# A change to a kernel

A Trainium2 kernel in raw Bass. Each change is traced through the code before it is run; then its result is given, and at the end why.

## The inputs

From the reference program:

~~~python
D_MODEL = 1024
BATCH = 1
SEQ = 256
DEPTH = 2
N_MIXERS = 2
N_A_LAYERS = (DEPTH + N_MIXERS - 1) // N_MIXERS
N_B_LAYERS = DEPTH // N_MIXERS
ATTN_HEAD_DIM = 128
ATTN_HEADS = D_MODEL // ATTN_HEAD_DIM
MOBA_BLOCK = 256
MOBA_TOPK = 3
Q_CHUNK = 128
ROPE_THETA = 10000.0
SSM_EXPAND = 2
SSM_D_INNER = SSM_EXPAND * D_MODEL
SSM_HEAD_DIM = 64
SSM_HEADS = SSM_D_INNER // SSM_HEAD_DIM
SSM_GROUPS = 8
SSM_HEADS_PER_GROUP = SSM_HEADS // SSM_GROUPS
SSM_STATE = 128
SSM_CONV = 4
SSM_CHUNK = 128
SSM_CONV_DIM = SSM_D_INNER + 2 * SSM_GROUPS * SSM_STATE
SSM_IN_DIM = SSM_D_INNER + SSM_CONV_DIM + SSM_HEADS
D_FF = 2816
EPS = 1e-6
DEPTH_2 = 1
HG_HEADS = 8
HG_DK = 128
HG_DV = D_MODEL // HG_HEADS
HG_CHUNK = 64
RET_HEADS = 8
RET_DV = D_MODEL // RET_HEADS
RET_DK = RET_DV // 2
RET_CHUNK = 128
ROPE_BASE = 10000.0
HG_Q = HG_HEADS * HG_DK
HG_V = HG_HEADS * HG_DV
RET_Q = RET_HEADS * RET_DK
RET_V = RET_HEADS * RET_DV
D_IN = sum(SPLITS)
_drawn_inputs = setup_inputs
def setup_inputs(seed=0):
    out = dict(first_inputs(seed))
    for name, value in second_inputs(seed + 1).items():
        if name != "x":
            out[name + "_2"] = value
    return out
def setup_inputs(seed=0):
    import zlib
    import numpy as np
    out = dict(_drawn_inputs(seed))
    spreads = {}
    factors = {'attn_q_norm': 4.641,
     'attn_k_norm': 5.414,
     'ssm_conv_b': 3.041,
     'norm_g_2': 6.492,
     'b_ada_2': 6.115,
     'hg_lb_logits_2': 8.0,
     'hg_norm_g_2': 8.0,
     'ret_norm_g_2': 8.0}
    for name, (base, spread) in spreads.items():
        noise = np.random.default_rng([zlib.crc32(name.encode()), seed]).standard_normal(out[name].shape)
        drawn = base * np.exp(spread * noise) if base else spread * noise
        out[name] = __import__('jax').numpy.asarray(drawn.astype(out[name].dtype))
    for name, factor in factors.items():
        out[name] = (out[name] * factor).astype(out[name].dtype)
    return out
~~~

## The kernel

This version passes the check below. Parts that the changes do not touch are left out, as marked.

~~~python
from contextlib import ExitStack
import numpy as np
import concourse.bass as bass
from concourse import mybir
F32 = mybir.dt.float32
R32 = mybir.dt.float32r
I32 = mybir.dt.int32
U32 = mybir.dt.uint32
ALU = mybir.AluOpType
ACT = mybir.ActivationFunctionType
X_AXIS = mybir.AxisListType.X
P = 128
SEQ = 256
TT = SEQ // P
D = 1024
KD = D // P
# ... lines 17 to 26 left out
GROUPS = 8
# ... lines 28 to 40 left out
SLOTS = 3
# ... lines 42 to 48 left out
ROUND = 1.5 * 2.0 ** 23
def first_constants():
    i = np.arange(P)
    ident = np.eye(P)
    causal = np.where(i[None, :] <= i[:, None], 0.0, MASKED)
    runsum = (i[:, None] <= i[None, :]) * 1.0
    freq = np.broadcast_to(10000.0 ** (-np.arange(HALF) / HALF), (P, HALF))
    head = i[:, None]
    group_of_head = (head // HPG == np.arange(GROUPS)) * 1.0
    head_in_group = (head % HPG == np.arange(HPG)) * 1.0
    return np.concatenate([ident, causal, causal.T, runsum, np.ones((P, P)), freq, group_of_head, head_in_group],
                          1).astype(np.float32)
FIRST = {"ident": (0, P), "causal": (P, P), "causal_t": (2 * P, P), "runsum": (3 * P, P), "ones": (4 * P, P),
         "freq": (5 * P, HALF), "group_of_head": (5 * P + HALF, GROUPS), "head_in_group": (5 * P + HALF + GROUPS, HPG)}
FIRST_W = 5 * P + HALF + GROUPS + HPG
def second_constants():
    i = np.arange(P)
    s, t = i[:, None], i[None, :]
    own = i[:, None] // HG_C * HG_C + np.arange(HG_C)[None, :]
    masks = [s == own]
    for level in range(1, LEVELS + 1):
        b, h = 2 ** level, 2 ** (level - 1)
        masks.append((s // b == own // b) & (s % b < h) & (own % b >= h))
    masks = np.concatenate([m * 1.0 for m in masks], 1)
    gamma = np.log(1.0 - 2.0 ** (-5.0 - np.arange(RH)))
    rel = t - s
    decay = np.concatenate([np.where(rel >= 0, np.exp(g * np.maximum(rel, 0)), 0.0) * RDK ** -0.5 for g in gamma], 1)
    xi = np.concatenate([np.exp(gamma[2 * j + (i[:, None] >= RDK)] * (t + 1.0)) for j in range(RH // 2)], 1)
    zeta = np.exp(gamma[None, :] * (P - 1.0 - i[:, None])) * RDK ** -0.5
    inv = 1.0 / (10000.0 ** np.linspace(0.0, 1.0, RHALF))
    ang = np.arange(SEQ)[:, None] * inv.astype(np.float32).astype(np.float64)[None, :]
    cos = np.cos(ang).reshape(TT, P, RHALF).transpose(1, 0, 2).reshape(P, TT * RHALF)
    sin = np.sin(ang).reshape(TT, P, RHALF).transpose(1, 0, 2).reshape(P, TT * RHALF)
    keep = np.broadcast_to((np.arange(SEQ) % HG_C != 0) * 1.0, (P, SEQ))
    return np.concatenate([masks, decay, xi, zeta, cos, sin, keep], 1).astype(np.float32)
SECOND, _at = {}, 0
for _name, _w in (("levels", (LEVELS + 1) * HG_C), ("decay", RH * P), ("xi", RH // 2 * P), ("zeta", RH),
                  ("cos", TT * RHALF), ("sin", TT * RHALF), ("keep", SEQ)):
    SECOND[_name] = (_at, _w)
    _at += _w
SECOND_W = _at
ROWS, _at = {}, 0
for _name, _n in (("ffn1_norm", 16), ("mix_norm", 16), ("ffn2_norm", 16), ("norm_g_2", 8), ("ssm_norm", 16),
                  ("ssm_conv_b", 32), ("c_2", 8), ("hg_lb_logits_2", 16)):
    ROWS[_name] = (_at, _n)
    _at += _n
assert _at == P
# ... lines 96 to 101 stand in the diff
    FIRST_UNIT[_name] = UNITS
    UNITS += _n
def place(unit, step=0, per=0):
    return unit + per * step, unit % SLOTS, unit // SLOTS + per // SLOTS * step
def build(nc, w, out):
    with ExitStack() as ctx:
        sems = {}
        def sem(name):
            if name not in sems:
                sems[name] = ctx.enter_context(nc.semaphore(name))
            return sems[name]
        counts = {}
        def in_order(engine, name):
            def order(*instructions):
                for i in instructions:
                    i.then_inc(sem(name), 1)
# ... lines 118 to 124 stand in the diff
            assert offset + size <= nc.sbuf_usable_end, (name, offset + size - nc.sbuf_usable_end)
            return t, offset + -(-size // 64) * 64
        def keep(name, shape, dt=F32):
            t, top[0] = at(top[0], name, shape, dt)
            return t
        def region(start):
            end = [start]
            def take(name, shape, dt=F32):
                t, end[0] = at(end[0], name, shape, dt)
                return t
            return take, end
        x = keep("x", [P, TT, D])
        hT = keep("hT", [P, KD, 2, SEQ], R32)
        hT_hi, hT_lo = hT[:, :, 0, :], hT[:, :, 1, :]
        raw = keep("raw", [P, SLOTS, UNIT])
        w_hi = keep("w_hi", [P, SLOTS, UNIT], R32)
        w_lo = keep("w_lo", [P, SLOTS, UNIT], R32)
        ffn_tiles = top[0]
        silu_g = keep("silu_g", [P, TT, FC])
        hid = keep("hid", [P, TT, FC])
        hidT_hi = keep("hidT_hi", [P, 2, SEQ], R32)
        hidT_lo = keep("hidT_lo", [P, 2, SEQ], R32)
        const1 = keep("const1", [P, FIRST_W])
        cols = keep("cols", [P, P])
        taps = keep("taps", [P, P])
        sumsq = keep("sumsq", [P, 2, TT])
        meansq = keep("meansq", [P, TT])
        rstd = keep("rstd", [P, TT])
        half_rstd_and_use = keep("half_rstd_and_use", [P, TT + 1])
        half_rstd, table_use = half_rstd_and_use[:, 0:TT], half_rstd_and_use[:, TT:TT + 1]
        neg_half = keep("neg_half", [P, 2 * SH])
        gate2 = keep("gate2", [P, D])
        mod_cols = keep("mod_cols", [P, 16])
        gain2 = keep("gain2", [P, KD])
# ... lines 159 to 165 stand in the diff
            return const1[:, a:a + n]
        ident, ones = c1("ident"), c1("ones")
        def col(name, n, count=1):
            a = ROWS[name][0] + n
            return cols[:, a:a + count]
        start, start_end = region(WORK + 8192)
        rows_in = start("rows_in", [P, P])
        taps_in = start("taps_in", [P, P])
        pos_i = start("pos_i", [P, TT], I32)
        pos_f = start("pos_f", [P, TT])
        angle = start("angle", [P, 2, TT, HALF])
        turns = start("turns", [P, 2, TT, HALF])
        trig = start("trig", [P, 2, TT, HALF])
        norm, _ = region(WORK)
        xn = norm("xn", [P, TT, D])
        ffn, _ = region(WORK + 7 * 8192)
        hidT = ffn("hidT", [P, 2, SEQ])
        hidT_parts = ((hidT_hi, hidT_lo), (ffn("odd_hidT_hi", [P, 2, SEQ], R32), ffn("odd_hidT_lo", [P, 2, SEQ], R32)))
        SEEN = (slice(0, P), slice(P, 3 * P))
        r, r_end = region(WORK)
        oT_hi = (r("oT_hi", [P, 4, SEQ], R32), hT_hi[:, 4:8, :])
        oT_lo = (r("oT_lo", [P, 4, SEQ], R32), hT_lo[:, 4:8, :])
        r, r_end = region(WORK + 8192)
        late_start = (nc.sbuf_usable_end - 6 * 1024) // 64 * 64
        rope_c = {}
        late, _ = region(late_start)
        for name in ("q", "k"):
            for part in ("cos", "sin"):
                rope_c[name, part] = late(f"{name}_{part}", [P, TT, 2, HALF])
        gains = late("qk_gains", [P, 2, HD])
        qk = r("qk", [P, TT, 2 * D])
        v_sb = r("v_sb", [P, TT, D])
        qk_sq = r("qk_sq", [P, TT, 512])
        qk_ss = r("qk_ss", [P, TT, 2 * HEADS])
        qk_ms = r("qk_ms", [P, TT, 2 * HEADS])
        qk_rstd = r("qk_rstd", [P, TT, 2 * HEADS])
        rope_a = r("rope_a", [P, TT, 4, HD])
        rope_b = r("rope_b", [P, TT, 4, HD])
        qkT = r("qkT", [P, 2, 2, SEQ])
        prob = r("prob", [P, 2, 3 * P])
        probT = r("probT", [P, 2, 3 * P])
        top_s = r("top_s", [P, HEADS, TT])
        bias_s = r("bias_s", [P, HEADS, TT])
        sum_s = r("sum_s", [P, HEADS, TT])
        inv_s = r("inv_s", [P, HEADS, TT])
        assert max(r_end[0], start_end[0]) <= late_start
        r, r_end = region(WORK)
        conv = r("conv", [P, 2, 4, SEQ])
        r, r_end = region(WORK)
# ... lines 215 to 240 left out
        r, r_end = region(WORK)
# ... lines 242 to 315 left out
        def split_lo(dve, unit, step=0, per=0):
            if unit >= UNITS:
                return
            n, slot, _ = place(unit, step, per)
            dve.wait_ge(sem("hi_ready"), n + 1)
            to, src, hi = w_lo[:, slot, :], raw[:, slot, :], w_hi[:, slot, :]
            if unit == FIRST_UNIT["ssm_dt"]:
                to = step_weights(w_hi, slot)[:, :, SH:2 * SH]
                src, hi = (step_weights(part, slot)[:, :, 0:SH] for part in (raw, w_hi))
            dve.tensor_tensor(to, src, hi.bitcast(F32), ALU.subtract).then_inc(sem("lo_ready"), 1)
# ... lines 326 to 343 left out
        def linear_unit(pe, unit, k0, tiles, a_hi, a_lo, banks, ready=None):
            hi, lo = use_unit(pe, unit)
            for kk in range(4):
                k = k0 + kk
                if ready:
                    pe.wait_ge(sem(ready[0] + "_hi"), ready[1] + k + 1)
                for t in range(TT):
                    a = a_hi[:, k, t * P:(t + 1) * P]
                    pe.matmul(psum[:, banks[t], :], a, hi[:, kk, :], start=k == 0, stop=False)
                    pe.matmul(psum[:, banks[t], :], a, lo[:, kk, :], start=False, stop=False)
            for kk in range(4):
                k = k0 + kk
                if ready:
                    pe.wait_ge(sem(ready[0]), ready[1] + k + 1)
                for t in range(TT):
                    m = pe.matmul(psum[:, banks[t], :], a_lo[:, k, t * P:(t + 1) * P], hi[:, kk, :], start=False,
                                  stop=k == tiles - 1)
            m.then_inc(sem("unit_used"), 1)
        def last_by_tokens(pe, unit, tiles, a_hi, a_lo, banks, first_done):
            hi, lo = use_unit(pe, unit)
            for t in range(TT):
                to = psum[:, banks[t], :]
                for kk in range(4):
                    k = tiles - 4 + kk
                    a, b = a_hi[:, k, t * P:(t + 1) * P], a_lo[:, k, t * P:(t + 1) * P]
                    pe.matmul(to, a, hi[:, kk, :], start=False, stop=False)
                    pe.matmul(to, a, lo[:, kk, :], start=False, stop=False)
                    m = pe.matmul(to, b, hi[:, kk, :], start=False, stop=kk == 3)
                m.then_inc(sem("unit_used" if t else first_done), 1)
        def turned_chunk(pe, unit, banks, ready=None, between=None):
            for j in range(2):
                hi, lo = use_unit(pe, unit + j)
                tiles = [(c, psum[:, banks[c // 2], (c % 2) * SEQ:(c % 2 + 1) * SEQ], slice(c * P, (c + 1) * P))
                         for c in range(4)]
                for kk in range(4):
                    k = 4 * j + kk
                    if ready:
                        pe.wait_ge(sem(ready[0] + "_hi"), ready[1] + k + 1)
                    for c, to, cs in tiles:
                        pe.matmul(to, hi[:, kk, cs], hT_hi[:, k, :], start=k == 0 and c % 2 == 0, stop=False,
                                  skip_group_check=True)
                        pe.matmul(to, lo[:, kk, cs], hT_hi[:, k, :], start=False, stop=False, skip_group_check=True)
                for kk in range(4):
                    k = 4 * j + kk
                    if ready:
                        pe.wait_ge(sem(ready[0]), ready[1] + k + 1)
                    for c, to, cs in tiles:
                        m = pe.matmul(to, hi[:, kk, cs], hT_lo[:, k, :], start=False, stop=k == KD - 1,
                                      skip_group_check=True)
                m.then_inc(sem("unit_used"), 1)
                if j == 0 and between:
                    between()
        def joint_banks(c):
            b = 4 * (c % 2)
            return (b, b + 1, b + 2, b + 3)
# ... lines 399 to 419 stand in the diff
        def turned_x(n, k):
            at_ = (k % 2) * SEQ if k >= 2 or n == 4 else 0
            return psum[:, turned_x_bank(n, k), at_:at_ + SEQ]
        def last_of_bank(n, k):
            return k if k < 2 and n != 4 else k | 1
        def squares(act, n, parts=((0, 0), (0, 1), (1, 0), (1, 1))):
            for h, t in parts:
                if n:
                    act.wait_ge(sem("x_added"), 4 * (n - 1) + (2 * t + h if n in BY_TILE else 2 * h + t) + 1)
                else:
                    act.wait_ge(sem("x_in"), 16 * TT)
                cs = slice(512 * h, 512 * (h + 1))
                act.activation(xn[:, t, cs], x[:, t, cs], ACT.Square, scale=D ** -0.5, accum_out=sumsq[:, h, t:t + 1])\
                   .then_inc(sem("sumsq"), 1)
        HALVES = (slice(0, D // 2), slice(D // 2, D))
        def norm_act(act, n, gain, deferred, late_unit=UNITS):
            if not deferred:
                squares(act, n, [(0, 0), (1, 0), (0, 1)])
                for t, cs in ((0, HALVES[0]), (0, HALVES[1]), (1, HALVES[1])):
                    act.wait_ge(sem("rstd"), rstd_count(n, t))
                    act.activation(xn[:, t, cs], x[:, t, cs], ACT.Copy, scale=rstd[:, t:t + 1]).then_inc(sem("xn_act"), 1)
            if gain:
                hT_hi_tiles(act, n, gain, range(KD))
            if deferred:
                squares(act, n)
            split_hi(act, late_unit)
        def hT_hi_tiles(act, n, gain, ks):
            for k in ks:
                act.wait_ge(sem("xT"), KD * n + last_of_bank(n, k) + 1)
                act.activation(hT_hi[:, k, :], turned_x(n, k), ACT.Copy, scale=col(gain[0], gain[1] + k))\
                   .then_inc(sem("hT_hi"), 1)
        def hT_lo_tiles(dve, n, gain, ks):
            for k in ks:
                dve.wait_ge(sem("hT_hi"), KD * n + last_of_bank(n, k) + 1)
                dve.scalar_tensor_tensor(hT_lo[:, k, :], turned_x(n, k), col(gain[0], gain[1] + k),
                                         hT_hi[:, k, :].bitcast(F32), ALU.mult, ALU.subtract).then_inc(sem("hT"), 1)
        BY_TILE = (4, 6)
        def rstd_count(n, t=0):
            return n + sum(m < n for m in BY_TILE) + t + 1
        def tokenwise_norm_pool(pool, n):
            order = in_order(pool, "gpsimd_order")
            done = 4 * n
            pool.wait_ge(sem("sumsq"), done + 1)
            order(pool.tensor_scalar(meansq[:, 0:1], sumsq[:, 0, 0:1], 1.0, EPS, ALU.mult, ALU.add))
            pool.wait_ge(sem("sumsq"), done + 2)
            order(pool.tensor_tensor(meansq[:, 0:1], meansq[:, 0:1], sumsq[:, 1, 0:1], ALU.add))
            pool.tensor_tensor(rstd[:, 0:1], meansq[:, 0:1], neg_half[:, 0:1], ALU.pow).then_inc(sem("rstd"), 1)
# ... lines 467 to 487 left out
        def norm_dve(dve, n, gain, deferred, units=()):
# ... lines 489 to 493 left out
            if gain:
                all_first = n in (2, 3, 5)
                hT_lo_tiles(dve, n, gain, range(KD if all_first else 4))
                for unit in early:
                    split_lo(dve, unit)
                if not all_first:
                    hT_lo_tiles(dve, n, gain, range(4, KD))
            for unit in late:
                split_lo(dve, unit)
# ... lines 503 to 538 left out
        def ffn_sp(sp, f, names, layer):
# ... lines 540 to 550 left out
            def first_unit():
                dst = raw_unit(0)
                for k in (0, 2):
                    for side, src in enumerate((gate, up)):
# ... lines 555 to 574 left out
        def ffn_pe(pe, f, n, before_last=None):
            done = NFC * FFNS.index(f)
            first, second_, loop, last = ffn_units(f)
            def gate_and_up(u, c, parity, step=0, per=0, ready=False):
                banks = pair_banks(parity)
                for j in range(2):
                    n_, slot, _ = place(u + j, step, per)
                    hi, lo = (part[:, slot, :].rearrange("p (k n) -> p k n", k=4) for part in (w_hi, w_lo))
                    if u + j:
                        pe.wait_ge(sem("hi_ready"), n_ + 1)
                    for kk in range(4):
# ... lines 586 to 588 left out
                        if ready:
                            pe.wait_ge(sem("hT_hi"), KD * n + k + 1)
                        for t in range(TT):
                            pe.matmul(psum[:, banks[t], :], hT_hi[:, k, t * P:(t + 1) * P], hi[:, kk, :],
                                      start=k == 0, stop=False)
                    for kk in range(4):
                        k = 4 * j + kk
                        if ready:
                            pe.wait_ge(sem("hT"), KD * n + k + 1)
                        for t in range(TT):
                            pe.matmul(psum[:, banks[t], :], hT_lo[:, k, t * P:(t + 1) * P], hi[:, kk, :],
                                      start=False, stop=False)
                    pe.wait_ge(sem("lo_ready"), n_ + 1)
                    for kk in range(4):
                        k = 4 * j + kk
                        for t in range(TT):
                            m = pe.matmul(psum[:, banks[t], :], hT_hi[:, k, t * P:(t + 1) * P], lo[:, kk, :],
# ... lines 606 to 609 left out
            def down(u, c, parity, step=0, per=0, start=False):
# ... lines 611 to 613 left out
                hi, lo = (part[:, slot, :].rearrange("p (k n) -> p k n", k=2) for part in (w_hi, w_lo))
                for k in range(2):
                    for t in range(TT):
                        a, b = (part[:, k, t * P:(t + 1) * P] for part in hidT_parts[parity])
                        for h in range(2):
                            to, cs = psum[:, 4 + 2 * t + h, :], slice(512 * h, 512 * h + 512)
                            pe.matmul(to, a, hi[:, k, cs], start=start and k == 0, stop=False)
                            pe.matmul(to, a, lo[:, k, cs], start=False, stop=False)
                            m = pe.matmul(to, b, hi[:, k, cs], start=False, stop=False)
                m.then_inc(sem("unit_used"), 1)
            def last_down(u, c):
                hi, lo = (part[:, u % SLOTS, :].rearrange("p (k n) -> p k n", k=2) for part in (w_hi, w_lo))
                pe.wait_ge(sem("lo_ready"), u + 1)
                pe.wait_ge(sem("ffn_hidT"), done + c + 1)
                for part, (t, h) in enumerate(last_parts(f)):
                    to, cs = psum[:, 4 + 2 * t + h, :], slice(512 * h, 512 * h + 512)
                    for k in range(2):
                        a, b = (both[:, k, t * P:(t + 1) * P] for both in hidT_parts[c % 2])
                        pe.matmul(to, a, hi[:, k, cs], start=False, stop=False)
                        pe.matmul(to, a, lo[:, k, cs], start=False, stop=False)
                        m = pe.matmul(to, b, hi[:, k, cs], start=False, stop=k == 1)
                    m.then_inc(sem("unit_used" if part == 3 else "down_part"), 1)
            gate_and_up(first, 0, 0, ready=True)
# ... lines 637 to 696 left out
        def ffn_dve(dve, f, before_last=None, ada=None):
# ... lines 698 to 713 left out
            def hidden_lo(c, parity):
                dve.wait_ge(sem("ffn_hidT_hi"), done + c + 1)
                hi, lo = hidT_parts[parity]
                dve.tensor_tensor(lo[:, :, :], hidT[:, :, :], hi[:, :, :].bitcast(F32), ALU.subtract)\
                   .then_inc(sem("ffn_hidT"), 1)
            split_lo(dve, first + SLOTS)
            times_gate(0, 0)
            turn(0)
            split_lo(dve, first + 1 + SLOTS)
            split_lo(dve, second_ + SLOTS)
            hidden_lo(0, 0)
            times_gate(1, 1)
            split_lo(dve, second_ + 1 + SLOTS)
            turn(1)
            def chunk(u, c, parity, step=0, per=0, pieces=()):
                split_lo(dve, u + SLOTS, step, per)
# ... lines 730 to 734 left out
                split_lo(dve, u + 1 + SLOTS, step, per)
                split_lo(dve, u + 2 + SLOTS, step, per)
# ... lines 737 to 744 left out
            split_lo(dve, last + SLOTS)
# ... lines 746 to 748 left out
            split_lo(dve, last + 1 + SLOTS)
            hidden_lo(TAIL, TAIL % 2)
            split_lo(dve, last + 2 + SLOTS)
# ... lines 752 to 754 left out
            for part, (t, h) in enumerate(last_parts(f)):
# ... lines 756 to 874 left out
        def start_dve(dve):
# ... lines 876 to 880 left out
            def first_lo(k):
# ... lines 882 to 886 left out
                part = dve.tensor_tensor(w_lo[:, 0, cs], raw[:, 0, cs], w_hi[:, 0, cs].bitcast(F32), ALU.subtract)
# ... lines 888 to 896 left out
            split_lo(dve, 1)
            hT_lo_tiles(dve, 0, ("ffn1_norm", 0), (6, 7))
            split_lo(dve, 2)
        def rope_tables_dve(dve):
            dve.wait_ge(sem("trig"), 1)
            sin, cos = trig[:, 0, :, :], trig[:, 1, :, :]
            for g, name in enumerate(("q", "k")):
# ... lines 904 to 952 left out
        def attn_sp(sp):
            u = FIRST_UNIT["qkv"]
            for c, n0 in enumerate(QKV_COLUMNS):
# ... lines 956 to 959 left out
        def load_by_rows(sp, stage, name):
            u = FIRST_UNIT[stage]
            for j, (k0, n) in enumerate(BY_ROWS):
                load_unit(sp, u + j, [(raw_unit((u + j) % SLOTS)[:, k:k + 2, :], src)
                                      for k, src in halves_of(name, k0, 512 * n)])
        def attn_pe(pe):
            norm_pe(pe, 1, True)
            u = FIRST_UNIT["qkv"]
            for c in range(6):
                if c >= 2:
                    pe.wait_ge(sem("qkv_copied"), TT * (c - 1))
                for j in range(2):
                    linear_unit(pe, u + 2 * c + j, 4 * j, KD, hT_hi, hT_lo, pair_banks(c),
                                ("hT", KD * 1) if c == 0 else None)
# ... lines 974 to 976 left out
            def wo_tile(j, k, ts=range(TT), high=True, low=True):
                n = BY_ROWS[j][1]
                pe.wait_ge(sem("lo_ready" if low else "hi_ready"), u + j + 1)
                hi, lo = (part[:, (u + j) % SLOTS, :].rearrange("p (k n) -> p k n", k=4) for part in (w_hi, w_lo))
                pe.wait_ge(sem("oT"), k + 1)
                for t in ts:
# ... lines 983 to 986 left out
                    if low:
                        pe.matmul(to, a, lo[:, k % 4, :], start=False, stop=False)
# ... lines 989 to 1121 left out
        def attn_dve(dve):
            u = FIRST_UNIT["qkv"]
            norm_dve(dve, 1, ("mix_norm", 0), True, second_and_third("qkv"))
            for i in range(12):
# ... lines 1126 to 1129 left out
                if i < 11:
                    split_lo(dve, u + i + SLOTS)
# ... lines 1132 to 1139 left out
            for slot in range(12 - FIRST_SLOT, HEAD_SLOTS):
                bias_dve(dve, slot)
                low_of_o(dve, slot)
                if slot == 12 - FIRST_SLOT:
                    split_lo(dve, last + SLOTS)
                prob_dve(dve, slot)
                if slot == 9:
                    split_lo(dve, u + SLOTS)
            split_lo(dve, u + 1 + SLOTS)
# ... lines 1149 to 1208 left out
        def add_to_x(dve, stage, units, banks):
            u = FIRST_UNIT[stage]
            for h in range(2):
                for j in range(units - 1):
                    split_lo(dve, u + units * h + j + SLOTS)
                dve.wait_ge(sem("unit_used"), u + units * (h + 1))
                add_half(dve, h, banks[h])
                if h == 0:
                    split_lo(dve, u + units - 1 + SLOTS)
        def add_half(dve, h, banks, ts=range(TT)):
            cs = slice(512 * h, 512 * h + 512)
            for t in ts:
                dve.tensor_tensor(x[:, t, cs], psum[:, banks[t], :], x[:, t, cs], ALU.add).then_inc(sem("x_added"), 1)
# ... lines 1222 to 1224 left out
        ITEMS = GROUPS * TT
# ... lines 1226 to 1236 left out
        def ssm_sp(sp):
# ... lines 1238 to 1243 left out
            load_linear(sp, "ssm_z", "ssm_w_in", 0, (0, 4), DI // 512)
            for i, (h, q) in enumerate(OUT_UNITS):
# ... lines 1246 to 1248 left out
        def ssm_pe(pe):
# ... lines 1250 to 1254 left out
            def step_sizes():
                use_unit(pe, FIRST_UNIT["ssm_dt"])
                slot = FIRST_UNIT["ssm_dt"] % SLOTS
                for k in range(KD):
                    m = pe.matmul(psum[:, 6, :], w_hi[:, slot, 2 * SH * k:2 * SH * k + P], hT[:, k, :, :], start=k == 0,
# ... lines 1260 to 1270 left out
            for c in range(CHUNKS):
# ... lines 1272 to 1278 left out
                turned_chunk(pe, xbc_unit(c), (b, b + 1), ("hT", KD * 4) if c == 0 else None,
# ... lines 1280 to 1292 left out
            def z_unit(j):
# ... lines 1294 to 1298 left out
                hi, lo = use_unit(pe, FIRST_UNIT["ssm_z"] + j)
                for kk in range(4):
                    k = k0 + kk
                    for t in range(TT):
                        a, b = hT_hi[:, k, t * P:(t + 1) * P], hT_lo[:, k, t * P:(t + 1) * P]
                        pe.matmul(psum[:, t, :], a, hi[:, kk, :], start=k == 0, stop=False)
                        pe.matmul(psum[:, t, :], a, lo[:, kk, :], start=False, stop=False)
# ... lines 1306 to 1316 left out
            def outputs(i):
# ... lines 1318 to 1323 left out
                for hh in range(HPG):
                    for n, (weights, rows) in enumerate(parts):
# ... lines 1326 to 1342 left out
            for j in range(ITEMS // 2):
# ... lines 1344 to 1355 left out
            for i, (h, q) in enumerate(OUT_UNITS[:-1]):
                linear_unit(pe, FIRST_UNIT["ssm_out"] + i, 4 * q, KI, yT_hi, yT_lo, OUT_BANKS[h], ("yT", 0))
                if i == 0:
                    outputs(ITEMS - 2)
                    outputs(ITEMS - 1)
                    turn_y(1)
                    pe.wait_ge(sem("y"), ITEMS)
# ... lines 1363 to 1373 left out
        def ssm_act(act):
# ... lines 1375 to 1378 left out
            def copy_z(q):
                act.wait_ge(sem("unit_used"), FIRST_UNIT["ssm_z"] + 2 * q + 2)
# ... lines 1381 to 1391 left out
            for c in range(CHUNKS):
# ... lines 1393 to 1424 left out
                    exps(1)
                split_hi(act, u + 1 + SLOTS)
                if 1 <= c <= X_CHUNKS:
                    copy_rows(c - 1)
                if c == CHUNKS - 1:
                    cross_exps(1)
                for i in range(4):
                    tile = 4 * c + i
                    if tile == 4 * CHUNKS - 2:
                        split_hi(act, FIRST_UNIT["ssm_z"] + SLOTS)
                        copy_z(0)
                    act.wait_ge(sem("conv_out"), tile + 1)
                    if i == 0 and 2 <= c < X_CHUNKS:
                        act.wait_ge(sem("rows_ready"), c - 1)
                    to = xT[:, c % 2, i, :] if c < X_CHUNKS else bcT[:, tile - 4 * X_CHUNKS, :]
                    act.activation(to, conv[:, c % 2, i, :], ACT.Silu, bias=col("ssm_conv_b", tile))\
                       .then_inc(sem("xbc"), 1)
            def group_squares(q):
                if q < 2:
                    act.wait_ge(sem("y_gated_early"), q + 1)
                else:
                    act.wait_ge(sem("y_gated"), q - 1)
                for t in range(TT):
                    for g in (2 * q, 2 * q + 1):
                        cs = slice(GW * g, GW * (g + 1))
                        act.activation(z[:, t, cs], y[:, t, cs], ACT.Square, accum_out=y_ss[:, t, g:g + 1])\
                           .then_inc(sem("y_ss"), 1)
            def group_scale(q):
                act.wait_ge(sem("y_rstd"), q + 1)
                for t in range(TT):
                    for g in (2 * q, 2 * q + 1):
                        cs = slice(GW * g, GW * (g + 1))
                        act.activation(y[:, t, cs], y[:, t, cs], ACT.Copy, scale=y_rstd[:, t, g:g + 1])\
                           .then_inc(sem("y_scaled"), 1)
            def silu_z(q):
                act.wait_ge(sem("z"), q + 1)
                zq = z[:, :, 512 * q:512 * (q + 1)]
                act.activation(zq, zq, ACT.Silu).then_inc(sem("z_silu"), 1)
            def turned_y(q):
                for k in range(4 * q, 4 * q + 4):
                    act.wait_ge(sem("y_turned"), (k | 1) + 1)
                    act.activation(yT_hi[:, k, :], y_bank(k), ACT.Copy, scale=col("ssm_norm", k))\
                       .then_inc(sem("yT_hi"), 1)
            for j in range(1, ITEMS // 2):
                if j in (3, 7):
                    copy_z(j // 2)
                exps(2 * j)
# ... lines 1472 to 1477 stand in the diff
                    act.wait_ge(sem("x_skip"), ITEMS // 2 - 1)
                    turned_y(0)
                if j == 4:
                    copy_z(2)
                split_hi(act, FIRST_UNIT["ssm_z"] + j + SLOTS)
                if j == 3:
                    silu_z(0)
# ... lines 1485 to 1492 stand in the diff
            u = FIRST_UNIT["ssm_out"] + SLOTS
            act.wait_ge(sem("x_skip"), ITEMS)
            turned_y(1)
            group_squares(2)
            split_hi(act, u)
            group_scale(2)
            group_squares(3)
            split_hi(act, u + 1)
            turned_y(2)
            group_scale(3)
            split_hi(act, u + 2)
            turned_y(3)
            for j in range(3, 7):
                split_hi(act, u + j)
        def y_bank(k):
            b = 2 + 2 * (k // 4 % 2) + k % 4 // 2
            return psum[:, b, (k % 2) * SEQ:(k % 2 + 1) * SEQ]
        def ssm_pool(pool):
            for name, src in (("dt_bias", "ssm_dt_bias"), ("a_rate", "ssm_a_log"), ("d_skip", "ssm_d")):
                pool.dma_start(per_head[name][:, :], w[src][0].partition_broadcast(P)).then_inc(sem("per_head_in"), 16)
            tokenwise_norm_pool(pool, 4)
            order = in_order(pool, "gpsimd_order")
            def load_cum(pair):
                hs = slice(2 * HPG * pair, 2 * HPG * (pair + 1))
                pool.dma_start((cum_early, cum_late)[pair % 2][:, :, :], cum_dram[hs, :].partition_broadcast(P))\
                    .then_inc(sem(f"cum_in_{pair % 2}"), 16)
            pool.wait_ge(sem("cum_stored"), 16)
            load_cum(0)
            pool.wait_ge(sem("rows"), X_CHUNKS)
            pool.wait_ge(sem("dt"), 1)
            def group_rstd(q):
                gs = slice(2 * q, 2 * q + 2)
                pool.wait_ge(sem("y_ss"), 4 * (q + 1))
                order(pool.tensor_scalar(y_ms[:, :, gs], y_ss[:, :, gs], 1.0 / GW, EPS, ALU.mult, ALU.add))
                pool.tensor_tensor(y_rstd[:, :, gs], y_ms[:, :, gs],
                                   neg_half[:, 0:4].rearrange("p (t g) -> p t g", t=TT), ALU.pow)\
                    .then_inc(sem("y_rstd"), 1)
            for i in range(ITEMS):
                g, t = divmod(i, TT)
                src = xs[:, t, g * GW:(g + 1) * GW].rearrange("p (h d) -> p h d", d=SP)
                hs = slice(HPG * g, HPG * (g + 1))
                if i >= 2:
                    pool.wait_ge(sem("ssm_out"), i - t)
                if i in (5, 9):
                    load_cum((i + 3) // 4)
                pool.tensor_tensor(xdt[:, i % 2, :, :], src, by_channel(per_token["dt"][:, t, hs]), ALU.mult)\
                    .then_inc(sem("xdt"), 1)
# ... lines 1540 to 1560 left out
        def ssm_dve(dve):
# ... lines 1562 to 1566 left out
            split_lo(dve, early)
            hT_lo_tiles(dve, 4, ("mix_norm", KD), range(4, KD))
            split_lo(dve, late)
# ... lines 1570 to 1595 left out
            for c in range(CHUNKS):
                u = xbc_unit(c)
                if c == DT_CHUNK:
                    split_lo(dve, FIRST_UNIT["ssm_dt"] + SLOTS)
                split_lo(dve, u + SLOTS)
# ... lines 1601 to 1635 left out
                    differences(1)
                for j in range(2):
                    if c == CHUNKS - 1 and j:
                        split_lo(dve, u + 1 + SLOTS)
                        weigh(0)
                        weigh(1)
                    dve.wait_ge(sem("conv_first"), 4 * c + 2 * j + 2)
                    for back in range(1, TAPS):
                        steps = []
                        for i in (2 * j, 2 * j + 1):
                            tap = (TAPS - 1 - back) * 32 + 4 * c + i
                            to = conv[:, c % 2, i, back:SEQ]
                            src = psum[:, 2 * (c % 2) + j, (i % 2) * SEQ:(i % 2 + 1) * SEQ - back]
                            steps.append(dve.scalar_tensor_tensor(to, src, taps[:, tap:tap + 1], to, ALU.mult, ALU.add))
                        if back < TAPS - 1:
                            order(*steps)
                        else:
                            for step in steps:
                                step.then_inc(sem("conv_out"), 1)
                if c < CHUNKS - 1:
                    split_lo(dve, u + 1 + SLOTS)
            y_order = in_order(dve, "vector_order")
            def lo_of_y(q):
                for k in range(4 * q, 4 * q + 4):
                    dve.wait_ge(sem("yT_hi"), (k | 1) + 1)
                    dve.scalar_tensor_tensor(yT_lo[:, k, :], y_bank(k), col("ssm_norm", k),
                                             yT_hi[:, k, :].bitcast(F32), ALU.mult, ALU.subtract)\
                       .then_inc(sem("yT"), 1)
            def finish(i):
                g, t = divmod(i, TT)
                dve.wait_ge(sem("ssm_out"), i + 1)
                dve.wait_ge(sem("x_skip"), i + 1)
                to = y[:, t, g * GW:(g + 1) * GW].rearrange("p (h d) -> p h d", d=SP)
                dve.tensor_tensor(to, psum[:, 6 + i % 2, 0:GW].rearrange("p (h d) -> p h d", d=SP),
                                  x_skip[:, i % 2, :, :], ALU.add).then_inc(sem("y"), 1)
            def gate_y(q):
                cs = slice(512 * q, 512 * (q + 1))
                dve.wait_ge(sem("y"), 4 * (q + 1))
                dve.wait_ge(sem("z_silu"), q + 1)
                dve.tensor_tensor(y[:, :, cs], y[:, :, cs], z[:, :, cs], ALU.mult).then_inc(sem("y_gated"), 1)
            for j in range(1, ITEMS // 2):
                differences(2 * j)
                differences(2 * j + 1)
                split_lo(dve, FIRST_UNIT["ssm_z"] + j - 1 + SLOTS)
                finish(2 * j - 2)
                finish(2 * j - 1)
                weigh(2 * j)
# ... lines 1683 to 1691 stand in the diff
            u = FIRST_UNIT["ssm_out"]
            for q in (2, 3):
                split_lo(dve, u + q - 2 + SLOTS)
                lo_of_y(q)
            for j in range(2, 6):
                split_lo(dve, u + j + SLOTS)
            dve.wait_ge(sem("unit_used"), u + 6)
            add_half(dve, 0, OUT_BANKS[0])
            split_lo(dve, u + 6 + SLOTS)
            for t in range(TT):
                if t:
                    dve.wait_ge(sem("unit_used"), u + 8)
                else:
                    dve.wait_ge(sem("out_part"), 2)
                add_half(dve, 1, OUT_BANKS[1], (t,))
        TURNED = [0, 512, 1024, 1536]
        HG_I, HG_Z, RQ, RV, RZ, GA, GB = 2048, 3072, 4096, 5120, 6144, 7168, 8192
        CHUNKS2 = TURNED + [HG_I, HG_I + 512, RQ, RQ + 512, RV, RV + 512, HG_Z, HG_Z + 512, GA, GA + 512,
                            RZ, RZ + 512, GB, GB + 512]
        NT = len(TURNED)
        TICKS = 2 * (len(CHUNKS2) - NT)
        STEPS = 2 * (LEVELS + 1)
        LAST_PIECES, LAST_BANKS = 2, (3, 4)
        LAST = [(0, 0, 512), (1, 0, 512), (0, 512, 512)] + [(1, 512 + 512 // LAST_PIECES * i, 512 // LAST_PIECES)
                                                            for i in range(LAST_PIECES)]
        JOIN, OUT_A = STEPS + 3, STEPS + 4
        RET_TURN, RET_SCORES, RET_STATE, OUT_B = range(STEPS + 7, STEPS + 11)
        def second_sp(sp):
            u = FIRST_UNIT["in2"]
            for c, n0 in enumerate(CHUNKS2):
                for j in range(2):
                    n = u + 2 * c + j
                    load_unit(sp, n, [(raw_unit(n % SLOTS)[:, k:k + 2, :], src)
                                      for k, src in halves_of("w_in_2", 4 * j, n0)])
            load_by_rows(sp, "out2", "w_out_2")
            sp.wait_ge(sem("final_0"), 2)
            sp.dma_start(out[0, 0:P, :], xn[:, 0, :]).then_inc(sem("stored"), 16)
            sp.wait_ge(sem("final_1"), 1)
            sp.dma_start(out[0, P:SEQ, D // 2:D], xn[:, 1, D // 2:D]).then_inc(sem("stored"), 16)
            sp.wait_ge(sem("stored"), 16 * (TT + 1))
        def second_pe(pe):
            keep_busy(pe, BUSY_BEFORE_XN)
            norm_pe(pe, 6, False)
            u = FIRST_UNIT["in2"]
            def turn_m(half):
                pe.wait_ge(sem("m"), half + 1)
                for k in range(4 * half, 4 * half + 4):
# ... lines 1739 to 1742 left out
            for c in range(NT):
                if c >= 2:
                    pe.wait_ge(sem("in2_out"), c - 1)
                joint_chunk(pe, u + 2 * c, joint_banks(c), ("hT", KD * 6) if c == 0 else None)
            for i in range(TICKS):
# ... lines 1748 to 1750 left out
                hi, lo = use_unit(pe, u + 2 * NT + i)
                for kk in range(4):
# ... lines 1753 to 1755 left out
                    for t in range(TT):
                        to = psum[:, pair_banks(c)[t], :]
                        a, b = hT_hi[:, k, t * P:(t + 1) * P], hT_lo[:, k, t * P:(t + 1) * P]
                        pe.matmul(to, a, hi[:, kk, :], start=k == 0, stop=False)
                        pe.matmul(to, a, lo[:, kk, :], start=False, stop=False)
# ... lines 1761 to 1774 left out
        def first_rows_of_out2(pe, unit, n, turn_m):
            hi, lo = use_unit(pe, unit)
            for k in range(4):
                pe.wait_ge(sem("mT_hi"), k + 1)
                for t in range(TT):
                    a = mT_hi[:, k, t * P:(t + 1) * P]
                    for bank, cs in out2_pieces(n, t):
                        to = psum[:, bank, 0:cs.stop - cs.start]
                        pe.matmul(to, a, hi[:, k, cs], start=k == 0, stop=False)
                        pe.matmul(to, a, lo[:, k, cs], start=False, stop=False)
# ... lines 1785 to 1793 left out
        def last_rows_of_out2(pe, unit, n):
            hi, lo = use_unit(pe, unit)
            pe.wait_ge(sem("mT"), KD)
            for t in range(TT):
                for bank, cs in out2_pieces(n, t):
                    to = psum[:, bank, 0:cs.stop - cs.start]
                    for kk in range(4):
                        a, b = (part[:, 4 + kk, t * P:(t + 1) * P] for part in (mT_hi, mT_lo))
                        pe.matmul(to, a, hi[:, kk, cs], start=False, stop=False)
                        pe.matmul(to, a, lo[:, kk, cs], start=False, stop=False)
# ... lines 1804 to 1812 left out
        def second_pe_tick(pe, i):
# ... lines 1814 to 1883 left out
            if i == OUT_B:
                pe.wait_ge(sem("ret_state"), 1)
                pe.wait_ge(sem("ret_q_cross"), 1)
                for t in range(TT):
                    for h in range(RH):
                        bank = psum[:, 4 + 2 * t + h % 2, h // 2 * P:(h // 2 + 1) * P]
                        m = pe.matmul(bank, ret_att[:, h * TT + t, :], ret_v[:, t, h * P:(h + 1) * P],
                                      start=h < 2, stop=t == 0, skip_group_check=True)
                    for h in range(RH if t else 0):
                        rows = slice(h % 2 * RDK, (h % 2 + 1) * RDK)
                        bank = psum[:, 4 + 2 * t + h % 2, h // 2 * P:(h // 2 + 1) * P]
                        m = pe.matmul(bank, ret_q_cross[rows, h // 2, :], ret_state[rows, h // 2, :],
                                      start=False, stop=True, skip_group_check=True)
# ... lines 1897 to 1907 left out
        def second_act(act):
# ... lines 1909 to 1914 left out
            def hi_of_h(k):
                act.wait_ge(sem("h_act"), 2 * (k // 4) + k % 2 + 1)
                act.activation(hT_hi[:, k, :], h_tmp[:, k, :], ACT.Copy).then_inc(sem("hT_hi"), 1)
            def hi_at_once(k):
                act.wait_ge(sem("xT"), 6 * KD + last_of_bank(6, k) + 1)
                act.activation(hT_hi[:, k, :], turned_x(6, k), ACT.Identity, bias=mod_cols[:, k:k + 1],
                               scale=gain2[:, k:k + 1]).then_inc(sem("hT_hi"), 1)
# ... lines 1922 to 2040 left out
        def second_pool(pool):
            tokenwise_norm_pool(pool, 6)
            pool.wait_ge(sem("hT"), 7 * KD)
# ... lines 2044 to 2120 left out
        def second_dve(dve):
# ... lines 2122 to 2126 left out
            for n, l in enumerate((l0, l1)):
                dve.tensor_tensor(lb_e[:, n, :], l, lb_top[:, :], ALU.subtract).then_inc(sem("lb_parts"), 1)
            norm_dve(dve, 6, None, False)
            def modulated(k):
                dve.wait_ge(sem("hT_hi"), 6 * KD + last_of_bank(6, k) + 1)
                dve.tensor_scalar(h_tmp[:, k, :], turned_x(6, k), gain2[:, k:k + 1], mod_cols[:, k:k + 1],
                                  ALU.mult, ALU.add).then_inc(sem("h_dve"), 1)
            for k in range(KD):
                if k % 4 < 2:
                    modulated(k)
                if k == 4:
                    split_lo(dve, early)
                second_dve_lo(dve, k)
            split_lo(dve, late)
# ... lines 2141 to 2146 left out
            for c in range(NT):
                split_lo(dve, u + 2 * c + SLOTS)
                dve.wait_ge(sem("in2_low"), c + 1)
                dve.tensor_tensor(joint_out(c), joint_half(c, 0), joint_out(c), ALU.add).then_inc(sem("in2_sum"), 1)
                split_lo(dve, u + 2 * c + 1 + SLOTS)
# ... lines 2152 to 2168 left out
            for i in range(TICKS):
# ... lines 2170 to 2176 left out
                split_lo(dve, u + 2 * NT + i + SLOTS)
# ... lines 2178 to 2183 left out
            split_lo(dve, FIRST_UNIT["out2"] + SLOTS)
            for n, (t, a, width) in enumerate(LAST):
# ... lines 2186 to 2218 left out
        def second_dve_lo(dve, k):
            if k % 4 >= 2:
                dve.wait_ge(sem("hT_hi"), 6 * KD + k + 1)
            else:
                dve.wait_ge(sem("h_dve"), 2 * (k // 4) + k % 2 + 1)
            dve.tensor_tensor(hT_lo[:, k, :], h_tmp[:, k, :], hT_hi[:, k, :].bitcast(F32), ALU.subtract)\
               .then_inc(sem("hT"), 1)
# ... lines 2226 to 2402 left out
~~~

## The check

Each version is built for the chip and then run in the instruction-level simulator with its race detector on. The run must end, and the outputs must be finite and agree with the reference within bounds. A version can fail by a data race, a semaphore race, a deadlock, NaN or inf, wrong values, a read of memory that it has not written, or a refusal by the build. The simulator fills memory that was never written with NaN and refuses most reads of bytes that still belong to an earlier tile.

## Change 1, to the kernel above

~~~diff
--- before.py
+++ after.py
@@ -96,6 +96,7 @@
 STAGES = [("ffn1_0", 3 * NFC), ("qkv", 12), ("wo", 4), ("ffn2_0", 3 * NFC), ("ffn1_1", 3 * NFC), ("ssm_xbc", 10),
           ("ssm_dt", 1), ("ssm_xbc_last", 6), ("ssm_z", 8), ("ssm_out", 8), ("ffn2_1", 3 * NFC), ("in2", 36),
           ("out2", 4)]
+LINE = 512
 FFNS = ("ffn1_0", "ffn2_0", "ffn1_1", "ffn2_1")
 FIRST_UNIT, UNITS = {}, 0
 for _name, _n in STAGES:
@@ -118,7 +119,7 @@
                 counts[name] = counts.get(name, 0) + len(instructions)
                 engine.wait_ge(sem(name), counts[name])
             return order
-        top = [-(-nc.sbuf_base // 64) * 64]
+        top = [-(-nc.sbuf_base // LINE) * LINE]
         def at(offset, name, shape, dt=F32):
             t = nc.alloc_sbuf_tensor_at(name, shape, dt, offset=offset)
             size = int(np.prod(shape[1:])) * 4
@@ -159,7 +160,7 @@
         silu_c = keep("silu_c", [P, KD])
         last_ms = keep("last_ms", [P, 4])
         ones_r = keep("ones_r", [P, P], R32)
-        WORK = -(-top[0] // 128) * 128
+        WORK = -(-top[0] // LINE) * LINE
         psum = ctx.enter_context(nc.psum_tensor("psum", [P, 8, 512], F32))
         def c1(name):
             a, n = FIRST[name]
@@ -399,21 +400,38 @@
         def joint_chunk(pe, unit, banks, ready=None):
             for j in range(2):
                 hi, lo = use_unit(pe, unit + j)
+                apart = ready and j == 0
                 for kk in range(4):
                     k = 4 * j + kk
                     if ready:
+                        pe.wait_ge(sem(ready[0] + "_hi" if apart else ready[0]), ready[1] + k + 1)
+                    for c, b in enumerate(banks):
+                        cs = slice(c * P, (c + 1) * P)
+                        if apart and kk == 0 and b == turned_x_bank(6, 0):
+                            pe.wait_ge(sem("h_dve"), 1)
+                        if apart:
+                            pe.matmul(psum[:, b, 0:SEQ], hi[:, kk, cs], hT_hi[:, k, :], start=k == 0, stop=False,
+                                      skip_group_check=True)
+                            pe.matmul(psum[:, b, 0:SEQ], lo[:, kk, cs], hT_hi[:, k, :], start=False, stop=False,
+                                      skip_group_check=True)
+                        else:
+                            pe.matmul(psum[:, b, :].rearrange("p (s n) -> p s n", s=2), hi[:, kk, cs],
+                                      hT[:, k, :, :], start=k == 0, stop=False, skip_group_check=True)
+                for kk in range(4):
+                    k = 4 * j + kk
+                    if apart:
                         pe.wait_ge(sem(ready[0]), ready[1] + k + 1)
                     for c, b in enumerate(banks):
-                        pe.matmul(psum[:, b, :].rearrange("p (s n) -> p s n", s=2), hi[:, kk, c * P:(c + 1) * P],
-                                  hT[:, k, :, :], start=k == 0, stop=False, skip_group_check=True)
-                for kk in range(4):
-                    k = 4 * j + kk
-                    for c, b in enumerate(banks):
-                        m = pe.matmul(psum[:, b, 0:SEQ], lo[:, kk, c * P:(c + 1) * P], hT_hi[:, k, :], start=False,
-                                      stop=k == KD - 1, skip_group_check=True)
+                        cs = slice(c * P, (c + 1) * P)
+                        if apart:
+                            m = pe.matmul(psum[:, b, SEQ:2 * SEQ], hi[:, kk, cs], hT_lo[:, k, :], start=False,
+                                          stop=False, skip_group_check=True)
+                        else:
+                            m = pe.matmul(psum[:, b, 0:SEQ], lo[:, kk, cs], hT_hi[:, k, :], start=False,
+                                          stop=k == KD - 1, skip_group_check=True)
                 m.then_inc(sem("unit_used"), 1)
         def turned_x_bank(n, k):
-            banks = {0: (2, 3, 4, 6, 7), 2: (4, 5, 6, 7, 2), 4: (4, 5, 6, 7), 5: (2, 3, 4, 5, 6), 6: (2, 5, 4, 6, 7)}.get(n, (2, 3, 4, 6, 5))
+            banks = {0: (2, 3, 4, 6, 7), 2: (4, 5, 6, 7, 2), 4: (4, 5, 6, 7), 5: (2, 3, 4, 5, 6), 6: (3, 5, 4, 6, 7)}.get(n, (2, 3, 4, 6, 5))
             if len(banks) == 4:
                 return banks[k // 2]
             return banks[k if k < 2 else k // 2 + 1]
@@ -1472,6 +1490,8 @@
                 exps(2 * j + 1)
                 if j == 5:
                     group_squares(0)
+                if j == 7:
+                    group_squares(1)
                 if j < 7:
                     cross_exps(j + 1)
                 if j == 6:
@@ -1485,8 +1505,6 @@
                     silu_z(1)
                 if j == 5:
                     group_scale(0)
-                if j == 6:
-                    group_squares(1)
             group_scale(1)
             silu_z(2)
             silu_z(3)
@@ -1683,9 +1701,9 @@
                 weigh(2 * j + 1)
                 if j == 6:
                     lo_of_y(0)
-            split_lo(dve, FIRST_UNIT["ssm_z"] + ITEMS // 2 - 1 + SLOTS)
             finish(ITEMS - 2)
             finish(ITEMS - 1)
+            split_lo(dve, FIRST_UNIT["ssm_z"] + ITEMS // 2 - 1 + SLOTS)
             gate_y(2)
             lo_of_y(1)
             gate_y(3)
~~~

### Trace

1. Hunks in order.
 - `LINE = 512` is new. `top` and `WORK` round up to it, so every kept tile and every WORK region moves.
 - `joint_chunk` gains `apart`: chunk 0 with j = 0 uses separate hi and lo matmuls. It waits on `hT_hi`, `h_dve` and `hT`, and writes banks 0 to 3.
 - `turned_x_bank` for n = 6 changes from (2, 5, 4, 6, 7) to (3, 5, 4, 6, 7).
 - In `ssm_act`, `group_squares(1)` moves from the end of j = 6 to j = 7, after `exps(15)`.
 - In `ssm_dve`, the `split_lo` of unit ssm_z + 7 + SLOTS moves behind `finish(14)` and `finish(15)`.

2. Space. Each kept tile's size is a multiple of 64. The printed keeps are 8192 (x), 16384 (hT), 73728 (three weight buffers if UNIT is 2048 words), 8192 (FFN tiles), 2880 (const1), 1024 (cols and taps), 256 (four small statistics), 256 (neg_half), 4096 (gate2), 128, 128 and 512. They total 115776.
 - Rounding can add at most 448 bytes at the base and 448 more at WORK. With a base of 0, WORK goes from 115840 to 116224, a growth of 384.
 - The attention region ends at WORK + 8192 + 47744, about 172160. The FFN region ends at WORK + 63488, about 179712. Both are well under about 208 KiB.
 - The SSM and second-stage regions are left out, so their totals cannot be formed. The growth is under 1 KiB. Relative offsets from WORK and `ffn_tiles` are kept.

3. Which wait covers `hT_hi[:, k]` in the new first group? `ready` is ("hT", 48), so the wait is `hT_hi` ≥ 49 + k for k = 0 to 3.
 - Does count 49 + k mean tile k? The increments come from ACT through `hi_at_once` and `hi_of_h`; the issuing order is left out. The existing DVE reads fix it. `modulated(0)` waits for 49, and `second_dve_lo(0)` then reads tile 0. `modulated(1)` waits for 50. `second_dve_lo(2)` and `(3)` wait for 51 and 52 and read tiles 2 and 3.
 - Those reads are correct only with the order 0, 1, 2, 3. The new waits use that same order, and ACT alone increments for this norm.

4. Bank 3. `turned_x_bank(6, 0)` is now 3 (k = 0, below 2, five banks). k = 1 is bank 5, k = 2 and 3 bank 4, k = 4 and 5 bank 6, k = 6 and 7 bank 7. `joint_banks(0)` is (0, 1, 2, 3), so only k = 0 collides.
 - Could a start matmul overwrite bank 3 while it is read? Its readers are `hi_at_once(0)` on ACT and `modulated(0)` on DVE. The first is complete at `hT_hi` 49, waited on at kk = 0. The second increments `h_dve`, and the PE waits `h_dve` ≥ 1 when b == 3 and kk == 0, before either matmul on that bank.
 - `h_dve` is raised by DVE for k = 0, 1, 4, 5 in turn, so the value 1 is `modulated(0)`. Both increments ride on the reading instruction, which the Trainium skill's PSUM page makes a completion signal. Both readers are fenced.

5. Can the earlier use of bank 3 overlap the n = 6 transposes? Gate and up results of ffn2_1 are consumed before `ffn_hidT`. `last_down` waits for `ffn_hidT` ≥ done + c + 1. The x additions follow `last_down`, and the norm follows those additions. PE writes stay in PE order.
 - The banks of `keep_busy` and the body of `norm_pe` are left out. Bank 3 already takes transposes for n = 0, 1, 3 and 5, which shows no standing reservation.

6. Accumulation for one bank. At k = 0 the hi matmul on 0:256 has start true; lo then adds on 0:256. k = 1, 2, 3 add.
 - The second group writes 256:512 with start false. Is its first write an add onto stale data? The PSUM page says a first_mm clears the written-bits of the whole 2 KiB bank on the quadrants it touches. Columns 256 to 511 are therefore clear: k = 0 overwrites and k = 1 to 3 add.
 - No second start follows in this bank. For j = 1 the wide matmul reads `hT[:, k, :, :]` with start false, so both halves add. The lo matmul finishes at k = 7. The terms are the same hi·hi + lo·hi and hi·lo as before; only summation order differs.

7. Waits and progress in `joint_chunk`. The second group waits `hT` 49 to 52. j = 1 waits `hT` 53 to 56, which also covers the hi tiles. `m` is bound on both branches, and `unit_used` rises once per j.
 - Chunk 1 writes banks 4 to 7 after `hT` 56. By then each tile's PSUM reads are over: k = 2, 3, 6, 7 through `h_tmp` and `hT_hi`, the rest through `h_dve`.
 - Could the PE hold up DVE before these waits are met? The printed chain to `hT` needs transposes already issued on the PE, and `split_lo(dve, early)` needs only `hi_ready`. No cycle appears. Later chunks have `ready` None and take the old path.
 - Operands are the same R32 slices into 256 PSUM columns, as `turned_chunk` issues them.

8. ACT move. Old order: the end of j = 6 ran `group_squares(1)`. New order at j = 7: `copy_z(3)`, `exps(14)`, `exps(15)`, `group_squares(1)`, `split_hi`, `group_scale(1)`.
 - Data: it reads y groups 2 and 3, gated by `y_gated_early` ≥ 2, and overwrites z columns 512:1024. `copy_z(3)` concerns another quarter. The `y_ss` increments keep the order 0, 1, 2, 3.
 - Could Pool stall? `group_rstd(1)` waits `y_ss` ≥ 8, now behind `copy_z(3)` (unit_used ssm_z + 8) and `exps(15)`. Pool's position for it lies in left-out lines. Its consumer `group_scale(1)` is after the loop. A cycle would need `group_rstd(1)` ahead of an xdt item that the PE needs before z unit 7, or that `exps(15)` needs; no printed line shows that. It remains the least visible ordering.

9. DVE move. `finish(14)` and `finish(15)` need `ssm_out` 15 and 16. The PE raises them in `outputs(14)` and `outputs(15)`, after `linear_unit` of ssm_out + 0.
 - Does that unit need the moved split? The moved one is ssm_z + 10 = ssm_out + 2. Unit ssm_out + 0 is ssm_z + 8, split at j = 6 (6 − 1 + 3 = 8). Unit ssm_out + 1 is split at j = 7. So the PE gets through i = 0 first.
 - Its yT inputs come from `lo_of_y(0)` at j = 6, which is earlier on DVE. PE then waits `y` ≥ 16, supplied by these finishes. Split order stays ssm_out + 1, + 2, + 3, so the `lo_ready` counts keep their meaning. No wait was removed.

10. Weighing. No certain fault stands in the printed lines. The riskiest new access is the early start matmul on bank 3, closed by `pe.wait_ge(sem("h_dve"), 1)` together with the `hT_hi` wait. Remaining doubt lies in Pool's place for `group_rstd(1)` and in unseen region totals. The forecast is a pass.

Verdict before the run: it passes the check (chance of passing: 80 in 100).

### Result

The version passed the check. It also gave the right result on a Trainium2 chip.

## Why change 1 passed

A near version failed with a data race:

~~~text
PsumBankConflict: PSUM bank conflict (core 0): PE WRITE(psum) and the earlier DVE READ(psum) both use PSUM bank 2, partitions 0-31, and nothing orders them: the earlier instruction is DVE instruction #1429 and engine PE is only synchronized with DVE instructions through #1428.
[cut]
~~~

From that version to this one:

~~~diff
--- before.py
+++ after.py
@@ -408,4 +408,6 @@
                     for c, b in enumerate(banks):
                         cs = slice(c * P, (c + 1) * P)
+                        if apart and kk == 0 and b == turned_x_bank(6, 0):
+                            pe.wait_ge(sem("h_dve"), 1)
                         if apart:
                             pe.matmul(psum[:, b, 0:SEQ], hi[:, kk, cs], hT_hi[:, k, :], start=k == 0, stop=False,
@@ -430,5 +432,5 @@
                 m.then_inc(sem("unit_used"), 1)
         def turned_x_bank(n, k):
-            banks = {0: (2, 3, 4, 6, 7), 2: (4, 5, 6, 7, 2), 4: (4, 5, 6, 7), 5: (2, 3, 4, 5, 6), 6: (2, 5, 4, 6, 7)}.get(n, (2, 3, 4, 6, 5))
+            banks = {0: (2, 3, 4, 6, 7), 2: (4, 5, 6, 7, 2), 4: (4, 5, 6, 7), 5: (2, 3, 4, 5, 6), 6: (3, 5, 4, 6, 7)}.get(n, (2, 3, 4, 6, 5))
             if len(banks) == 4:
                 return banks[k // 2]
~~~

The easiest place to break is the first `start` matmul of chunk 0 into the bank that still holds transposed tile 0. Two engines read that bank: ACT in `hi_at_once(0)`, which raises `hT_hi`, and DVE in `modulated(0)`, which raises `h_dve`. DVE itself begins only after `hT_hi` reaches 49, the same count on which the PE now starts. That count therefore says nothing about the DVE read.

In the kernel before the change the PE waited for `hT` at 49. `second_dve_lo(0)` raises that only after waiting for `h_dve` at 1, so both readers were finished.

The near version has neither protection. Tile 0 lay in bank 2, which `joint_banks(0)` also names, and no `h_dve` wait stood there. The message names a PE write and a DVE read of bank 2; the DVE instruction is likely `modulated(0)`.

Here `pe.wait_ge(sem("h_dve"), 1)` precedes both matmuls into `turned_x_bank(6, 0)`, now bank 3. As bank 3 comes last in the loop, the wait falls after the matmuls into banks 0, 1 and 2. Moving the bank without the wait should only move the conflict to bank 3 (not run).

The PSUM page of the Trainium skill gives the rule: two engines on one bank and quadrant must be kept apart by a semaphore. The message reports that breach.

The trace in hindsight. Step 4 decided it: it separated the ACT and DVE readers and found the `h_dve` wait ahead of both bank 3 matmuls. Recounted against the code: `hT_hi` 49 to 52, `hT` 53 to 56, the bank list, the 115776-byte sum, `y_ss` 8 and units ssm_z + 8 to + 10 all hold. Two sentences are too broad, without harm to the forecast. Step 2 calls every kept tile's size a multiple of 64, but `sumsq` takes 16 bytes and `const1` 2864; `at` rounds the next offset up to 64, and the sum uses those rounded sizes. Step 1 says that every kept tile moves, which holds only if the base rounded to 64 is not already a multiple of 512; with the base of 0 that step 2 assumes, only the WORK regions move. 

Step 5 rested on left-out lines for `keep_busy` and `norm_pe`, step 8 for Pool's position of `group_rstd(1)`, step 2 for the remaining regions, and step 9 for the order in `OUT_UNITS`. The pass settles the doubts of steps 2 and 8 for the build and the simulated run: the regions fit and no deadlock arises. The correct chip result agrees.

To carry over. When a PE wait is weakened to an earlier semaphore so that matmuls start sooner, list every engine that still reads each destination PSUM bank, and check that a wait from which each reader's completion follows, directly or through another engine's waits, stands before the first matmul into it.
